# A change to a kernel

A Trainium2 kernel in raw Bass. Each change is traced through the code before it is run; then its result is given, and at the end why.

## The inputs

From the reference program:

~~~python
D_MODEL = 2048
BATCH = 1
SEQ = 256
DEPTH = 1
DEC_BATCH = 8
DEC_SEQ = 4
PAST_LEN = 2048
PAGE_SIZE = 128
MIX_WIDTH = D_MODEL
GLA_WIDTH = MIX_WIDTH // 2
GLA_HEADS = 4
GLA_DV = GLA_WIDTH // GLA_HEADS
GLA_DK = GLA_DV // 2
GLA_GATE_RANK = 16
GLA_TAU = 16.0
GLA_CHUNK = 16
MOBA_WIDTH = MIX_WIDTH - GLA_WIDTH
MOBA_HEADS = 8
MOBA_DH = MOBA_WIDTH // MOBA_HEADS
MOBA_BLOCK = 256
MOBA_TOPK = 3
MOBA_QBLOCK = 16
PEER_HEADS = 8
PEER_NKEYS = 128
PEER_EXPERTS = PEER_NKEYS * PEER_NKEYS
PEER_TOPK = 16
PEER_QDIM = 128
PEER_TOKEN_BLOCK = 128
PLE_DIM = 256
RMS_EPS = 1e-6
IN_WIDTHS = (GLA_HEADS * GLA_DK, GLA_HEADS * GLA_DK, GLA_WIDTH, GLA_WIDTH, GLA_GATE_RANK,
             MOBA_WIDTH, MOBA_WIDTH, MOBA_WIDTH)
IN_TOTAL = sum(IN_WIDTHS)
kernel_name = 'hymba_gla_moba_peer_decode_step'
_drawn_inputs = setup_inputs
def setup_inputs(seed: int = 0) -> dict:
    key = jax.random.key(seed)
    ks = jax.random.split(key, 24)
    n_pages = PAST_LEN // PAGE_SIZE
    n_used = DEC_BATCH * n_pages
    n_phys = n_used + (n_used + 3) // 4
    D = D_MODEL
    gla_k = GLA_HEADS * GLA_DK
    def nrm(k, shape, s=1.0):
        return s * jax.random.normal(k, shape, jnp.float32)
    return {
        'x_prompt': nrm(ks[0], (BATCH, SEQ, D)),
        'x_sample': nrm(ks[1], (DEC_BATCH, DEC_SEQ, D)),
        'cache_k': nrm(ks[2], (DEPTH, n_phys, PAGE_SIZE, MOBA_HEADS, MOBA_DH)),
        'cache_v': nrm(ks[3], (DEPTH, n_phys, PAGE_SIZE, MOBA_HEADS, MOBA_DH)),
        'state_gla': nrm(ks[4], (DEPTH, DEC_BATCH, GLA_HEADS, GLA_DK, GLA_DV)),
        'page_table': jax.random.permutation(ks[5], n_phys)[:n_used].reshape(DEC_BATCH, n_pages).astype(jnp.int32),
        'p_prompt': nrm(ks[6], (DEPTH, BATCH, SEQ, PLE_DIM)),
        'p_sample': nrm(ks[7], (DEPTH, DEC_BATCH, DEC_SEQ, PLE_DIM)),
        'g_mix': 1.0 + nrm(ks[8], (DEPTH, D), 0.1),
        'w_in': nrm(ks[9], (DEPTH, D, IN_TOTAL), D ** -0.5),
        'w_gate_up': nrm(ks[10], (DEPTH, GLA_GATE_RANK, gla_k), GLA_GATE_RANK ** -0.5),
        'b_gate': nrm(ks[11], (DEPTH, gla_k), 0.1),
        'g_gla_out': 1.0 + nrm(ks[12], (DEPTH, GLA_DV), 0.1),
        'w_out': nrm(ks[13], (DEPTH, MIX_WIDTH, D), MIX_WIDTH ** -0.5),
        'g_ffn': 1.0 + nrm(ks[14], (DEPTH, D), 0.1),
        'w_peer_q': nrm(ks[15], (DEPTH, D, PEER_HEADS * PEER_QDIM), D ** -0.5),
        'peer_sub_keys': nrm(ks[16], (DEPTH, PEER_HEADS, 2, PEER_NKEYS, PEER_QDIM // 2), (PEER_QDIM // 2) ** -0.5),
        'peer_u': nrm(ks[17], (DEPTH, PEER_EXPERTS, D), D ** -0.5),
        'peer_v': nrm(ks[18], (DEPTH, PEER_EXPERTS, D), PEER_HEADS ** -0.5),
        'w_ple_gate': nrm(ks[19], (DEPTH, D, D), D ** -0.5),
        'w_ple_proj': nrm(ks[20], (DEPTH, PLE_DIM, D), PLE_DIM ** -0.5),
        'g_final': 1.0 + nrm(ks[21], (D,), 0.1),
    }
def setup_inputs(seed=0):
    import zlib
    import numpy as np
    out = dict(_drawn_inputs(seed))
    spreads = {}
    factors = {}
    for name, (base, spread) in spreads.items():
        noise = np.random.default_rng([zlib.crc32(name.encode()), seed]).standard_normal(out[name].shape)
        drawn = base * np.exp(spread * noise) if base else spread * noise
        out[name] = __import__('jax').numpy.asarray(drawn.astype(out[name].dtype))
    for name, factor in factors.items():
        out[name] = (out[name] * factor).astype(out[name].dtype)
    return out
~~~

## The kernel

This version passes the check below. Parts that the changes do not touch are left out, as marked.

~~~python
from contextlib import ExitStack
import numpy as np
import concourse.bass as bass
from concourse import mybir
F32 = mybir.dt.float32
I32 = mybir.dt.int32
U32 = mybir.dt.uint32
ALU = mybir.AluOpType
ACT = mybir.ActivationFunctionType
AX = mybir.AxisListType
P = 128
D = 2048
KT = D // P
T = 256
DB, TQ = 8, 4
TS = DB * TQ
N = T + TS
PAST, PAGE = 2048, 128
NPG = PAST // PAGE
NBLK = PAST // 256
GH, GDK, GDV = 4, 128, 256
MH, DH = 8, 128
RANK = 16
PH, PK, PKEYS = 8, 16, 128
NEXP = PKEYS * PKEYS
HK = PH * PK
PLE = 256
EPS = 1e-6
NEG = -1e30
LOW = -3e38
SCALE = float(DH) ** -0.5
QG, KG, RG, VG, VM, QM, KM = 0, 4, 8, 16, 24, 32, 40
OT = VG
NIN = 48
NMO = 24
GT3 = (NIN - NMO) // DB
NOUT, NPQ, NPLE = 16, 8, 16
SLOTS = 4
WT = KT * P
WS = WT + KT * RANK
UNITS = 8
NU = 2 * P + TS
LAG = 20
UR, VR = 7, 5
V_AFTER = (1, 2, 1, 2, 1, 3, 3, 3, 3, 2, 2, 0, 0, 0, 0, 0)
LEVELS = (1, 2, 3, 4, 5, 6, 7)
NCONST = 12
class Link:
    def __init__(self, eng, sem):
        self.eng, self.sem, self.n, self.turn, self.per = eng, sem, 0, None, 0
    def count(self):
        return self.n if self.turn is None else self.turn * self.per + self.n
    def __call__(self, ins):
        self.n += 1
        ins.then_inc(self.sem, 1)
        self.eng.wait_ge(self.sem, self.count())
    def enter(self, turn, per):
        self.turn, self.per, self.first = turn, per, self.n
    def leave(self, turns):
        assert self.n - self.first == self.per, (self.n - self.first, self.per)
        self.n = self.first + turns * self.per
        self.turn = None
def program(nc, A, O):
    ctx = ExitStack()
    with ctx:
        def sb(name, shape, dt=F32):
            return ctx.enter_context(nc.sbuf_tensor(name, shape, dt))
        def sem(name):
            return ctx.enter_context(nc.semaphore(name))
# ... lines 70 to 72 left out
        big = sb("big", [P, 28160])
# ... lines 74 to 78 left out
        rstd = sb("rstd", [P, N])
        gmix = sb("gmix", [P, KT])
        gffn = sb("gffn", [P, KT])
        gfin = sb("gfin", [P, KT])
# ... lines 83 to 101 left out
        st = states[:, :, :].rearrange("p s c -> p (s c)")
# ... lines 103 to 126 left out
        cnat = big[:, 0:3 * D].rearrange("p (t c) -> p t c", c=D)
# ... lines 128 to 147 left out
        uring = slot[0:7]
# ... lines 149 to 171 left out
        posf = big[:, r0:r0 + 32].rearrange("p (s k) -> p s k", k=16)
        r0 += 32
        exf = big[:, r0:r0 + 48].rearrange("p (s k) -> p s k", k=16)
        r0 += 48
        iota16 = big[:, r0:r0 + 16]
        assert r0 + 16 <= 28160
        sq1 = proj[:, 0:KT, :]
        sqt = st[:, 0:N]
        assert 2 * D + 512 <= 2 * WS
        pleT = masks[:, :, :].rearrange("p m t -> p (m t)")[:, 0:PLE // P * N].rearrange("p (k n) -> p k n", n=N)
        late0, late1 = (wflat[:, 2 * WS + k * D:2 * WS + (k + 1) * D] for k in range(2))
        pnat = [late1, st[:, 0:D]]
        wple = ([late0, late1, st[:, 0:D]] + [uring[(NU - UR + i) % UR] for i in range(UR)] +
                [cnat[:, 2, :]] + [vring2[(NU - VR + i) % VR] for i in range(VR)])
        assert len(wple) == KT
        emb = big[:, 0:KT * T].rearrange("p (j n) -> p j n", n=T)
        sub_ = subk[:, :, :].rearrange("p h k -> p (h k)")
        gate = [sub_[:, i * T:(i + 1) * T] for i in range(2)]
        sqr = [sub_[:, (2 + i) * T:(3 + i) * T] for i in range(2)]
        sqa = rstd[:, 0:T]
        alike2 = masks[:, :, :].rearrange("p m t -> p (m t)")[:, 2 * N:2 * N + P]
        gfins = wflat[:, 2 * D:2 * D + 512]
        embs = flata[:, 2 * D:2 * D + 512]
        hs, hsT, gates, junk = (prod[:, i * 512:(i + 1) * 512] for i in range(4))
        ssum = small[:, 24:25]
        wz = wring[:, 0, WT:WT + KT * RANK].rearrange("p (k r) -> p k r", r=RANK)
        zT = st[0:RANK, 0:N]
        wgu = st[0:RANK, 512:1024]
        ps = ctx.enter_context(nc.psum_tensor("ps", [P, 8, 512], F32))
        epsc = small[:, 20:21]
        def sems(text):
            return [sem(n) for n in text.split()]
        subk_in = sem("subk_in")
        const_in, x_again, late_in, ple_in = sems("const_in x_again late_in ple_in")
# ... lines 206 to 213 left out
        sq_added, emb_mm, emb_out = sems("sq_added emb_mm emb_out")
# ... lines 215 to 235 left out
        top_done, exp_done, late_idx, u_read, gelu_done, coef_done = sems("top_done exp_done late_idx u_read gelu_done coef_done")
        diag_set, pe_units, yn_out, yt_mm, yt_out = sems("diag_set pe_units yn_out yt_mm yt_out")
        sig_done, gate_done, el_done, sqr_done, ssq_mm, tile_mm = sems("sig_done gate_done el_done sqr_done ssq_mm tile_mm")
# ... lines 239 to 241 left out
        sample_step = sem("sample_step")
        dve_own, act_own, stored, kv_stored, waits_over = sems("dve_own act_own stored kv_stored waits_over")
        HS_OUT, HST_MM, HST_OUT, GATES_MM, GATES_OUT, HS_NEW, HS_SQ, SS_MM, SS_OUT, YS_READY = range(1, 11)
        block = ctx.enter_context(nc.Block())
        TT = [(0, P), (P, P), (T, TS)]
        NG = NPG // 4
        W_OUT, W_PQ = NMO // SLOTS, (NMO + NOUT) // SLOTS
        n_pages = A["kT"].shape[0]
        tile_of = lambda j: min(j // P, 2)
        turns = NU // UNITS
        heads = 2 * PH
        tops = [0, 1]
# ... lines 254 to 258 left out
        def then_plain(eng):
            eng.sem_inc(waits_over, 1)
        @block.sync
        def _(sp):
# ... lines 263 to 269 left out
            def weights(turn, width, src, first):
                for k in range(SLOTS):
                    sp.wait_ge(w_slots_free, (turn + first) * SLOTS + k + 1)
                    sp.dma_start(wring[:, k, 0:width], src[bass.ds(turn * SLOTS + k, 1), :, :]
                                 .rearrange("a p w -> p (a w)")).then_inc(w_in[k], 16)
            def k_pages(b, *groups):
                for g in groups:
                    sp.wait_ge(k_free, b * NG + g + 1)
                    for pg in range(4):
                        page = sp.value_load(pages[0:1, bass.ds(b * NPG + g * 4 + pg, 1)], min_val=0, max_val=n_pages - 1)
                        sp.dma_start(kring[:, (g % 2) * 4 + pg, :, :].rearrange("p h k -> p (h k)"),
                                     A["kT"][bass.ds(page, 1), :, :].rearrange("a p c -> p (a c)")).then_inc(k_in[g % 2], 16)
            def v_pages(b, *pairs):
                for g in pairs:
                    sp.wait_ge(v_free, b * 2 * NG + g + 1)
                    for pg in range(2):
                        page = sp.value_load(pages[0:1, bass.ds(b * NPG + g * 2 + pg, 1)], min_val=0, max_val=n_pages - 1)
                        sp.dma_start(vring[(g % 4) * 2 + pg],
                                     A["v"][bass.ds(page, 1), :, :].rearrange("a p c -> p (a c)")).then_inc(v_in[g % 4], 16)
            def gla_weights(b, j):
                sp.wait_ge(gproj_free, b * GT3 + j + 1)
                sp.dma_start(wring[:, j, 0:WT], A["w_in"][bass.ds(b * GT3 + j, 1), :, :]
                             .rearrange("a p w -> p (a w)")).then_inc(gproj_in[j], 16)
# ... lines 293 to 347 left out
            for h in range(NPQ):
# ... lines 349 to 351 left out
                    sp.wait_ge(query_mm, h - 1)
                sp.dma_start(wring[:, h % 2, 0:WT], A["w_pq"][h, :, :]).then_inc(w_in[h % 2], 16)
                if h == 1:
                    sp.wait_ge(gs_out, 1)
                    sp.dma_start(O["s_prompt"], gsp).then_inc(kv_stored, 16)
            sp.dma_start(pleT, A["pleT"]).then_inc(ple_in, 16)
            sp.wait_ge(top_done, tops.index(heads - 1) + 1)
            for k in range(2):
                sp.dma_start(pnat[k], A["w_pp"][:, k, :]).then_inc(ple_in, 16)
            sp.dma_start(gfins, A["g_fins"]).then_inc(ple_in, 16)
            sp.dma_start(alike2, A["alike"]).then_inc(ple_in, 16)
            for j in range(NPLE):
                if j == 1:
                    sp.wait_ge(emb_mm, NPLE + 1)
                if 3 <= j < 3 + UR:
                    sp.wait_ge(u_read, NU - UR + (j - 3) + 1)
                if j == 3 + UR:
                    sp.wait_ge(u_read, NU)
                if j > 3 + UR:
                    sp.wait_ge(pe_units, NU - VR + (j - 4 - UR) + 1)
                sp.dma_start(wple[j], A["w_ple"][j, :, :]).then_inc(wple_in[j][0], 16)
            for q in range(4):
                sp.wait_ge(y_ready, 4 * q + 4)
                sp.dma_start(O["y"][:, 4 * q:4 * q + 4, :], emb[:, 4 * q:4 * q + 4, :]).then_inc(stored, 16)
            sp.wait_ge(sample_step, YS_READY)
            sp.dma_start(O["y_s"], hs).then_inc(stored, 16)
            sp.wait_ge(stored, 80)
        @block.gpsimd
        def _(pool):
            pool.memset(ones[:, :], 1.0).then_inc(ones_set, 1)
            def state_load(b, par):
                pool.dma_start(gstate[par], A["s0"][bass.ds(b, 1), :, :].rearrange("a p c -> p (a c)")).then_inc(state_in[par], 16)
            def state_store(b, par):
                pool.wait_ge(state_new, b + 1)
                then_plain(pool)
                pool.dma_start(O["s_new"][bass.ds(b, 1), :, :].rearrange("a p c -> p (a c)"), gstate[par]).then_inc(state_out, 16)
                pool.wait_ge(state_out, (b + 1) * 16)
                then_plain(pool)
# ... lines 390 to 399 left out
            def gather_u(j):
                if j < 2 * P and j % PK == 0:
                    pool.wait_ge(top_done, tops.index(j // PK) + 1)
                if j == 2 * P:
                    pool.wait_ge(late_idx, 1)
                if j >= UR:
                    pool.wait_ge(u_read, j - UR + 1)
                then_plain(pool)
                pool.indirect_dma_start(uring[j % UR], None, A["u"],
                                        bass.IndirectOffsetOnAxis(ap=eidx[:, j:j + 1], axis=0)).then_inc(u_in[j % UR], 16)
            def gather_v(j):
                before = j - VR
                if before >= 0:
                    pool.wait_ge(pe_units, before + 1)
                then_plain(pool)
                pool.indirect_dma_start(vring2[j % VR], None, A["vt"],
                                        bass.IndirectOffsetOnAxis(ap=eidx[:, j:j + 1], axis=0)).then_inc(vt_in[j % VR], 16)
# ... lines 417 to 427 left out
        def _(act):
# ... lines 429 to 431 left out
            def root(n):
                act.wait_ge(sum_sq, n)
                act.activation(rstd[:, :], ps[:, 7, 0:N], ACT.Sqrt, bias=epsc, scale=1.0 / D).then_inc(roots, 1)
            def copy_out(i, first, dst):
                for k in range(SLOTS):
                    act.wait_ge(w_slots_free, (i + first) * SLOTS + k + 1 + SLOTS)
                    act.activation(dst[:, bass.ds(i * SLOTS + k, 1), :].rearrange("p a n -> p (a n)"), ps[:, k, 0:N],
                                   ACT.Copy).then_inc(banks_free, 1)
            def values_out(q0):
                for t, (lo, n) in enumerate(TT):
                    for q in range(2):
                        m = 6 * (q0 == 0) + 2 * t + q
                        act.wait_ge(vt_done, m + 1)
                        act.activation(vnat[0:n, t, (q0 + q) * 512:(q0 + q + 1) * 512], ps[0:n, m % 4, :], ACT.Copy).then_inc(vt_out, 1)
            act.wait_ge(eps_set, 1)
            for q in range(4):
                act.wait_ge(x_in[q], 16)
                act.activation(sq1[:, 4 * q:4 * q + 4, :], xT[:, 4 * q:4 * q + 4, :], ACT.Square).then_inc(squares, 1)
            root(1)
            act.wait_ge(z_done, 1)
# ... lines 452 to 464 left out
            def gla_out(b, j):
                act.wait_ge(gproj_free, b * GT3 + j + 1 + GT3)
                act.activation(proj[:, bass.ds(b * GT3 + j, 1), :].rearrange("p a n -> p (a n)"), ps[:, 3, 0:N], ACT.Copy).then_inc(gbank_free, 1)
# ... lines 468 to 487 left out
            def decays(m):
                n = N if m < 2 else T
                act.wait_ge(exps_in, m + 1)
                act.activation(eq[:, :, 0:n], dist_e[:, :, 0:n], ACT.Relu, scale=-1.0)
                own(act.activation(ek[:, :, 0:n], dist_e[:, :, 0:n], ACT.Relu))
                act.activation(eq[:, :, 0:n], eq[:, :, 0:n], ACT.Exp, scale=-1.0)
                act.activation(ek[:, :, 0:n], ek[:, :, 0:n], ACT.Exp, scale=-1.0).then_inc(exps_out, 1)
            def prompt_exps(h):
                s = h % 2
                if h >= 2:
                    act.wait_ge(pq_s, h - 1)
                act.activation(pbias[s], pdist, ACT.Copy, scale=2.0 ** (-8.0 * (h + 1) / MH)).then_inc(pb_done, 1)
                act.wait_ge(pq_s, h + 1)
                for q, (lo, n) in enumerate(((0, P), (P, 2 * P))):
                    act.activation(pprob[s][:, lo:lo + n], pprob[s][:, lo:lo + n], ACT.Exp, bias=small[:, 4 * s + q:4 * s + q + 1],
                                   accum_out=small[:, 8 + 4 * s + q:9 + 4 * s + q]).then_inc(pe_done, 1)
            def prompt_copies(h):
                act.wait_ge(pt_mm, h + 1)
                act.activation(pprobT[h % 2], ps[:, 7, 0:384], ACT.Copy).then_inc(pt_out, 1)
                act.wait_ge(po_mm, h + 1)
                act.activation(proj[:, OT + 8 + h, 0:T], ps[:, 7, 0:T], ACT.Copy).then_inc(po_out, 1)
            act.wait_ge(late_in, 16)
            for m in range(len(LEVELS) + 1):
                decays(m)
                if m == 0:
                    for t, (lo, n) in enumerate(TT):
                        act.wait_ge(kend_t, t + 1)
                        act.activation(kend[0:n, t, :], ps[0:n, 4 + t, :], ACT.Copy).then_inc(kend_out, 1)
                prompt_exps(m)
                if m:
                    prompt_copies(m - 1)
            prompt_copies(MH - 1)
            for h in range(GH):
                act.wait_ge(og_out, 2 * h + 2)
                act.activation(osq[:, 2 * h:2 * h + 2, :], proj[:, OT + 2 * h:OT + 2 * h + 2, :], ACT.Square).then_inc(og_sq, 1)
            for h in range(GH):
                act.wait_ge(og_ssum, h + 1)
# ... lines 525 to 527 left out
            own(act.activation(gsp[:, 0:512], ps[:, 4, :], ACT.Copy))
            act.activation(gsp[:, 512:1024], ps[:, 5, :], ACT.Copy).then_inc(gs_out, 1)
            def query_copied(h):
                act.wait_ge(query_mm, h + 1)
                act.activation(qpT[:, h, :], ps[:, h % 2, 0:N], ACT.Copy).then_inc(query_out, 1)
            def scores_copied(h):
                act.wait_ge(score_mm, h + 1)
                for hf in range(2):
                    act.activation(scores01[:, h, :, hf, :], ps[:, 2 + 2 * (h % 2) + hf, 0:2 * P].rearrange("p (t k) -> p t k", k=P),
                                   ACT.Copy).then_inc(score_out, 1)
            def turned(t):
                for q in range(4):
                    act.wait_ge(cn_mm, 4 * t + q + 1)
                    act.activation(cnat[:, t, q * 512:(q + 1) * 512], ps[:, 4 + q, :], ACT.Copy).then_inc(cn_out, 1)
            def exponentials(head):
                c = slice(head * PK, (head + 1) * PK)
                act.wait_ge(top_done, tops.index(head) + 1)
                act.activation(weight[:, c], topv[:, c], ACT.Exp, bias=negm[:, head:head + 1],
                               accum_out=rsum[:, head:head + 1]).then_inc(exp_done, 1)
            def gelu(turn_):
                c = slice(turn_ * UNITS, (turn_ + 1) * UNITS)
                act.wait_ge(u_read, (turn_ + 1) * UNITS)
                act.activation(ghid[:, c], hid[:, c], ACT.Gelu).then_inc(gelu_done, 1)
            query_copied(0)
# ... lines 552 to 565 left out
            for q in range(4):
                act.wait_ge(score_mm, PH + q + 1)
                act.activation(scores2[:, q // 2, 4 * (q % 2):4 * (q % 2) + 4].rearrange("p a k -> p (a k)"), ps[:, q, :], ACT.Copy).then_inc(score_out, 1)
            turned(2)
            def diagonals(a, b):
                for j in range(a, b):
                    act.wait_ge(coef_done, j // UNITS + 1)
                    if j >= 4:
                        act.wait_ge(pe_units, j - 3)
                    token, n = (ident, P) if j < 2 * P else (fold, TS)
                    act.activation(diag[:, j % 4, 0:n], token[:, :], ACT.Copy, scale=coef[:, j:j + 1]).then_inc(diag_set, 1)
            def natural_out(t):
                act.wait_ge(pe_units, (t + 1) * P)
                for c in range(4):
                    act.activation(ynat[t][:, c * 512:(c + 1) * 512], ps[:, 4 * t + c, :], ACT.Copy).then_inc(yn_out, 1)
            def embedding_out(a, b):
                for j in range(a, b):
                    act.wait_ge(emb_mm, j + 1)
                    act.wait_ge(yt_mm, 1 if j < 8 else 2)
                    act.activation(emb[:, j, :], ps[:, 1 + j % 3, 0:T], ACT.Copy).then_inc(emb_out, 1)
            def square(j):
                act.wait_ge(el_done, j + 1)
                if j >= 2:
                    act.wait_ge(sq_summed, j - 1)
                act.activation(sqr[j % 2], emb[:, j, :], ACT.Square).then_inc(sqr_done, 1)
            for turn_ in range(turns - 2):
                if turn_ >= 2:
                    diagonals((turn_ - 2) * UNITS, (turn_ - 1) * UNITS)
                    if turn_ - 2 == P // UNITS:
                        natural_out(0)
                if turn_ % 2 == 0 and 0 < turn_ < 2 * heads:
                    exponentials(turn_ // 2)
                if turn_ % 2 and 2 <= turn_ // 2 <= PH + 1:
                    exponentials(heads + turn_ // 2 - 2)
                if turn_:
                    gelu(turn_)
            diagonals(2 * P, 2 * P + 4)
            natural_out(1)
            diagonals(2 * P + 4, 2 * P + 8)
            embedding_out(0, 8)
            diagonals(2 * P + 8, 2 * P + 10)
            embedding_out(8, NPLE)
            act.wait_ge(emb_mm, NPLE + 1)
            act.activation(embs, ps[:, 1 + NPLE % 3, :], ACT.Copy).then_inc(emb_out, 1)
            diagonals(2 * P + 10, 2 * P + 12)
            gelu(turns - 2)
            done = 2 * P + 12
            for j in range(NPLE):
                if j == 4:
                    gelu(turns - 1)
                act.wait_ge(tile_mm, j + 1)
                if j >= 2:
                    act.wait_ge(gate_done, j - 1)
                act.activation(gate[j % 2], ps[:, 4 + j % 4, 0:T], ACT.Sigmoid).then_inc(sig_done, 1)
                if j:
                    square(j - 1)
                diagonals(done, min(done + V_AFTER[j], NU))
                done += V_AFTER[j]
                if j == 11:
                    act.wait_ge(pe_units, NU)
                    act.wait_ge(u_read, NU)
                    act.activation(hs, ps[:, 0, :], ACT.Copy).then_inc(sample_step, 1)
                if j == 13:
                    act.wait_ge(sample_step, HST_MM)
                    act.activation(hsT, ps[:, 1, :], ACT.Copy).then_inc(sample_step, 1)
            square(NPLE - 1)
            act.wait_ge(ssq_mm, 1)
            act.activation(rstd[:, 0:T], ps[:, 3, 0:T], ACT.Sqrt, bias=epsc, scale=1.0 / D).then_inc(roots, 1)
            act.wait_ge(sample_step, GATES_MM)
            act.activation(gates, ps[:, 2, :], ACT.Sigmoid).then_inc(sample_step, 1)
            act.wait_ge(sample_step, HS_NEW)
            act.activation(junk, hs, ACT.Square, accum_out=ssum).then_inc(sample_step, 1)
            act.wait_ge(sample_step, SS_MM)
            act.activation(ssum, ps[:, 1, 0:1], ACT.Sqrt, bias=epsc, scale=1.0 / D).then_inc(sample_step, 1)
        @block.tensor
        def _(pe):
# ... lines 642 to 644 left out
            def sum_squares(n):
                pe.wait_ge(sq_added, n)
                pe.matmul(ps[:, 7, 0:N], ones[:, :], rstd[:, :], start=True, stop=True).then_inc(sum_sq, 1)
            def tiles(i, first, rhs, normed_first=None):
                for k in range(SLOTS):
                    pe.wait_ge(w_in[k], (i + first + 1) * 16)
                    pe.wait_ge(banks_free, (i + first) * SLOTS + k + 1)
                    for kt in range(KT):
                        if k == 0 and normed_first is not None:
                            pe.wait_ge(normed, normed_first + kt + 1)
                        mm = pe.matmul(ps[:, k, 0:N], wring[:, k, kt * P:(kt + 1) * P], rhs[:, kt, :],
                                       start=(kt == 0), stop=(kt == KT - 1))
                    mm.then_inc(w_slots_free, 1)
# ... lines 658 to 670 left out
            def turn_values(q0):
                for t, (lo, n) in enumerate(TT):
                    for q in range(2):
                        m = 6 * (q0 == 0) + 2 * t + q
                        if m >= 4:
                            pe.wait_ge(vt_out, m - 3)
                        for f in range(4):
                            mm = pe.transpose(ps[0:n, m % 4, f * P:(f + 1) * P], proj[:, VG + 4 * (q0 + q) + f, lo:lo + n], ident[:, :])
                        mm.then_inc(vt_done, 1)
# ... lines 680 to 695 left out
            def block_sums(b):
                pe.wait_ge(psum_in, b + 1)
                for a in range(2):
                    mm = pe.matmul(ps[0:TS, 2, a:NBLK:2], rowpair[a], psum8[:, 0:NG], start=True, stop=True)
                mm.then_inc(bsum_mm, 1)
            def masks_back(b):
                pe.wait_ge(sel_in, b + 1)
                for a in range(2):
                    mm = pe.matmul(ps[:, 2, 0:NG], torows[:, a * P:(a + 1) * P], s8[:, 40 + a:48:2], start=(a == 0), stop=(a == 1))
                mm.then_inc(sel_mm, 1)
            def row_maxima(b):
                pe.wait_ge(max_in, b + 1)
                for j in range(4):
                    mm = pe.matmul(ps[0:TS, 2, j:j + 1], rowof[j], psum8[:, 4:5], start=True, stop=True)
                mm.then_inc(max_mm, 1)
            def maximum_back(b):
                pe.wait_ge(top_in, b + 1)
                pe.matmul(ps[:, 2, 0:1], torows[:, 2 * P:3 * P], s8[:, 48:49], start=True, stop=True).then_inc(top_mm, 1)
            def turn(b):
                pe.wait_ge(sx_done, 2 * b + 2)
                then_plain(pe)
                for g in range(NG):
                    pe.transpose(ps[:, 4, g * P:(g + 1) * P], sprob[:, g * PAGE:(g + 1) * PAGE], ident[:, :])
                pe.transpose(ps[0:TS, 5, 0:TS], sownp, ident[0:TS, 0:TS]).then_inc(pT_mm, 1)
                pe.matmul(ps[:, 2, 0:1], alike, small[:, 17:18], start=True, stop=False)
                pe.matmul(ps[:, 2, 0:1], torows[:, 2 * P:3 * P], small[0:TS, 19:20], start=False, stop=True).then_inc(den_mm, 1)
            def gla_tile(b, j, second):
                if not second:
                    pe.wait_ge(gproj_in[j], (b + 1) * 16)
                    pe.wait_ge(gbank_free, b * GT3 + j + 1)
                for kt in range(KT // 2 * second, KT // 2 * (1 + second)):
                    mm = pe.matmul(ps[:, 3, 0:N], wring[:, j, kt * P:(kt + 1) * P], aT[:, kt, :],
                                   start=(kt == 0), stop=(kt == KT - 1))
                if second:
                    mm.then_inc(gproj_free, 1)
# ... lines 731 to 748 left out
            def own_heads(b):
                pe.wait_ge(so_out, 2 * b + 2)
                pe.wait_ge(sot_out, b + 1)
                for h in range(MH):
                    mm = pe.matmul(ps[:, 1, TS + h * TQ:TS + (h + 1) * TQ], so[:, h * DH:(h + 1) * DH], fold[:, h * TQ:(h + 1) * TQ], start=True, stop=True)
                mm.then_inc(sot_mm, 1)
# ... lines 755 to 772 left out
                def early(b):
                    if following > 1:
                        pages_scores(b + 2, 0)
                    if following > 0:
                        block_sums(b + 1)
# ... lines 778 to 806 left out
            def request_state(b):
                pe.wait_ge(state_in[b % 2], (b // 2 + 1) * 16)
                pe.wait_ge(vb_done, b + 1)
                if b:
                    pe.wait_ge(state_new, b)
                for j in range(8):
                    pe.matmul(ps[:, 3, j * TQ:(j + 1) * TQ], gstate[b % 2][:, (j // 2) * GDV + (j % 2) * P:(j // 2) * GDV + (j % 2 + 1) * P],
                              qe[:, j // 2, b * TQ:(b + 1) * TQ], start=True, stop=True)
                for h in range(GH):
                    mm = pe.matmul(ps[:, 4 + h // 2, (h % 2) * GDV:(h % 2 + 1) * GDV], kend[0:TS, 2, h * P:(h + 1) * P],
                                   vb[b % 2][:, h * GDV:(h + 1) * GDV], start=True, stop=True)
                mm.then_inc(state_mm, 1)
            def prompt_scores(h):
                if h:
                    pe.wait_ge(pq_s, h)
                pe.matmul(ps[:, 6, 0:P], proj[:, QM + h, 0:P], proj[:, KM + h, 0:P], start=True, stop=True)
                pe.matmul(ps[:, 6, P:3 * P], proj[:, QM + h, P:T], proj[:, KM + h, 0:T], start=True, stop=True).then_inc(pq_mm, 1)
# ... lines 824 to 871 left out
            def out_half(k, half):
                for kt in range(8 * half, 8 * half + 8):
                    if not half:
                        pe.wait_ge(og_done, kt + 1)
                    mm = pe.matmul(ps[:, k, 0:N], wring[:, k, kt * P:(kt + 1) * P], proj[:, OT + kt, :], start=(kt == 8), stop=(kt == 7))
                if not half:
                    mm.then_inc(w_slots_free, 1)
# ... lines 879 to 892 left out
            def query_tile(h):
                pe.wait_ge(w_in[h % 2], (NMO + NOUT) // SLOTS * 16 + (h // 2 + 1) * 16)
                if h >= 2:
                    pe.wait_ge(query_out, h - 1)
                for kt in range(KT):
                    if h == 0:
                        pe.wait_ge(normed, KT + kt + 1)
                    mm = pe.matmul(ps[:, h % 2, 0:N], wring[:, h % 2, kt * P:(kt + 1) * P], aT[:, kt, :], start=(kt == 0), stop=(kt == KT - 1))
                mm.then_inc(query_mm, 1)
            def head_scores(h):
                pe.wait_ge(query_out, h + 1)
                if h == 1:
                    pe.wait_ge(cn_out, 4)
                if h >= 2:
                    pe.wait_ge(score_out, 2 * h - 2)
                for t in range(2):
                    for hf in range(2):
                        rows = slice(64 * hf, 64 * hf + 64)
                        mm = pe.matmul(ps[:, 2 + 2 * (h % 2) + hf, t * P:(t + 1) * P], qpT[rows, h, t * P:(t + 1) * P],
                                       subk[rows, h, :], start=True, stop=True)
                mm.then_inc(score_mm, 1)
            def sample_scores():
                pe.wait_ge(score_out, 2 * PH)
                for q in range(4):
                    for f in range(4):
                        h, hf = 4 * (q % 2) + f, q // 2
                        rows = slice(64 * hf, 64 * hf + 64)
                        for c in range(4):
                            mm = pe.matmul(ps[c * TS:(c + 1) * TS, q, f * P:(f + 1) * P], qpT[rows, h, T:N], subk[rows, h, :],
                                           start=True, stop=True, tile_position=(64 * hf, c * TS), skip_group_check=True)
                    mm.then_inc(score_mm, 1)
# ... lines 924 to 952 left out
            pe.wait_ge(cn_out, 12)
            def embedding(a, b):
                for j in range(a, b):
                    if j >= 3:
                        pe.wait_ge(emb_out, j - 2)
                    for kt in range(2):
                        mm = pe.matmul(ps[:, 1 + j % 3, 0:T], pnat[kt][:, j * P:(j + 1) * P], pleT[:, kt, 0:T], start=(kt == 0), stop=(kt == 1))
                    mm.then_inc(emb_mm, 1)
            def sample_embedding():
                pe.wait_ge(emb_out, NPLE - 2)
                for kt in range(2):
                    for c in range(4):
                        mm = pe.matmul(ps[c * TS:(c + 1) * TS, 1 + NPLE % 3, :], pleT[:, kt, T:N], pnat[kt][:, c * 512:(c + 1) * 512],
                                       start=(kt == 0), stop=(kt == 1), tile_position=(0, c * TS), skip_group_check=True)
                mm.then_inc(emb_mm, 1)
            def back(t):
                pe.wait_ge(yn_out, 4 * t + 4)
                for kt in range(KT):
                    mm = pe.transpose(ps[:, 4 * t + kt // 4, (kt % 4) * P:(kt % 4 + 1) * P], ynat[t][:, kt * P:(kt + 1) * P], ident[:, :])
                mm.then_inc(yt_mm, 1)
            def prompt_rows(a, b):
                for j in range(a, b):
                    t = j // P
                    pe.wait_ge(diag_set, j + 1)
                    pe.wait_ge(vt_in[j % VR], (j // VR + 1) * 16)
                    for c in range(4):
                        mm = pe.matmul(ps[:, 4 * t + c, :], diag[:, j % 4, :], vring2[j % VR][:, c * 512:(c + 1) * 512],
                                       start=(j % P == 0), stop=(j % P == P - 1), skip_group_check=True)
                    mm.then_inc(pe_units, 1)
            def sample_residual():
                pe.wait_ge(yt_out, 1)
                for f in range(4):
                    for c in range(4):
                        pe.matmul(ps[c * TS:(c + 1) * TS, 0, f * P:(f + 1) * P], xT[:, 4 * c + f, T:N], ident[:, :],
                                  start=(f == 0), stop=False, tile_position=(0, c * TS), skip_group_check=True)
            def sample_rows(a, b):
                for j in range(a, b):
                    pe.wait_ge(diag_set, j + 1)
                    pe.wait_ge(vt_in[j % VR], (j // VR + 1) * 16)
                    for c in range(4):
                        mm = pe.matmul(ps[c * TS:(c + 1) * TS, 0, :], diag[:, j % 4, 0:TS], vring2[j % VR][:, c * 512:(c + 1) * 512],
                                       start=False, stop=(j == NU - 1), tile_position=(0, c * TS), skip_group_check=True)
                    mm.then_inc(pe_units, 1)
            def gate_tile(j):
                pe.wait_ge(*wple_in[j])
                if j >= 4:
                    pe.wait_ge(sig_done, j - 3)
                for kt in range(KT):
                    mm = pe.matmul(ps[:, 4 + j % 4, 0:T], wple[j][:, kt * P:(kt + 1) * P], xT[:, kt, 0:T], start=(kt == 0), stop=(kt == KT - 1))
                mm.then_inc(tile_mm, 1)
            prompt_rows(0, P + UNITS)
            back(0)
            prompt_rows(P + UNITS, 2 * P)
            sample_residual()
            sample_rows(2 * P, 2 * P + 4)
            back(1)
            sample_rows(2 * P + 4, 2 * P + 5)
            pe.wait_ge(ple_in, 16 * 5)
            embedding(0, 8)
            sample_rows(2 * P + 5, 2 * P + 7)
            embedding(8, NPLE)
            sample_embedding()
            sample_rows(2 * P + 7, 2 * P + 9)
            pe.wait_ge(yt_out, 2)
            pe.wait_ge(emb_out, NPLE + 1)
            done = 2 * P + 9
            for j in range(NPLE):
                gate_tile(j)
                sample_rows(done, done + V_AFTER[j])
                done += V_AFTER[j]
                if j == 12:
                    pe.wait_ge(sample_step, HS_OUT)
                    for f in range(4):
                        mm = pe.transpose(ps[:, 1, f * P:(f + 1) * P], hs[:, f * P:(f + 1) * P], ident[:, :])
                    mm.then_inc(sample_step, 1)
            pe.wait_ge(sample_step, HST_OUT)
            for kt in range(KT):
                h_ = hsT[:, (kt % 4) * P + (kt // 4) * TS:(kt % 4) * P + (kt // 4 + 1) * TS]
# ... lines 1031 to 1034 left out
            mm.then_inc(sample_step, 1)
            pe.wait_ge(sq_summed, NPLE)
            pe.matmul(ps[:, 3, 0:T], ones[:, :], sqa, start=True, stop=True).then_inc(ssq_mm, 1)
            pe.wait_ge(sample_step, HS_SQ)
            pe.matmul(ps[:, 1, 0:1], alike2, ssum, start=True, stop=True).then_inc(sample_step, 1)
        @block.vector
        def _(dve):
            own = Link(dve, dve_own)
            dve.memset(epsc, EPS).then_inc(eps_set, 1)
            def normalise(n, src, dst, gain, then):
                dve.wait_ge(roots, n)
                own(dve.reciprocal(rstd[:, :], rstd[:, :]))
                for kt in range(KT):
                    dve.scalar_tensor_tensor(out=dst[:, kt, :], in0=src[:, kt, :], scalar=gain[:, kt:kt + 1],
                                             in1=rstd[:, :], op0=ALU.mult, op1=ALU.mult).then_inc(then, 1)
            def add_square(x_):
                own(dve.tensor_tensor(sqt, x_, x_, ALU.mult))
                own(dve.tensor_tensor(rstd[:, :], rstd[:, :], sqt, ALU.add))
# ... lines 1053 to 1082 left out
            def queries(b):
                dve.tensor_copy(qpad.rearrange("p (h x) -> p h x", x=TS + TQ)[:, :, 0:TQ],
                                proj[:, QM:QM + MH, bass.ds(T + b * TQ, TQ)]).then_inc(qp_done, 1)
# ... lines 1086 to 1118 left out
            def heads_out(b):
                dve.wait_ge(sot_mm, b + 1)
                dve.tensor_copy(proj[:, OT + 8:OT + 16, bass.ds(T + b * TQ, TQ)],
                                ps[:, 1, TS:2 * TS].rearrange("p (h t) -> p h t", t=TQ)).then_inc(sot_out, 1)
# ... lines 1123 to 1141 left out
            def distances(m):
                B = 2 << m
                n = N if m < 2 else T
                blocks = lambda a: a.rearrange("p (c x) -> p c x", x=B)
                for h in range(GH):
                    src = blocks(cumb[:, h, 0:n])
                    ins = dve.tensor_tensor(blocks(dist_e[:, h, 0:n]), src, src[:, :, B // 2 - 1:B // 2].broadcast_to([P, n // B, B]), ALU.subtract)
                ins.then_inc(exps_in, 1)
            def decayed(m):
                n = N if m < 2 else T
                dve.wait_ge(exps_out, m + 1)
                dve.tensor_tensor(qs[:, :, 0:n], proj[:, QG:QG + 4, 0:n], eq[:, :, 0:n], ALU.mult)
                dve.tensor_tensor(ks[:, :, 0:n], proj[:, KG:KG + 4, 0:n], ek[:, :, 0:n], ALU.mult).then_inc(lev_in, 1)
                dve.wait_ge(lev_in, m + 2)
# ... lines 1156 to 1174 left out
            def own_values(b):
                dve.tensor_scalar(vb[b % 2], vnat[0:TS, 2, 0:1024], tokb[:, b:b + 1], None, ALU.mult).then_inc(vb_done, 1)
            def request_state(b):
                dve.wait_ge(state_mm, b + 1)
                dve.tensor_copy(proj[:, OT:OT + 8, T + b * TQ:T + (b + 1) * TQ], ps[:, 3, 0:8 * TQ].rearrange("p (j t) -> p j t", t=TQ))
                for h in range(GH):
                    s_ = gstate[b % 2][:, h * GDV:(h + 1) * GDV]
                    ins = dve.scalar_tensor_tensor(out=s_, in0=s_, scalar=ebend[:, h, b:b + 1],
                                                   in1=ps[:, 4 + h // 2, (h % 2) * GDV:(h % 2 + 1) * GDV], op0=ALU.mult, op1=ALU.add)
                ins.then_inc(state_new, 1)
            def prompt_scores(h):
                s = h % 2
                dve.wait_ge(pb_done, h + 1)
                dve.wait_ge(pq_mm, h + 1)
                if h >= 2:
                    dve.wait_ge(pt_mm, h - 1)
                own(dve.scalar_tensor_tensor(out=pprob[s], in0=ps[:, 6, 0:384], scalar=SCALE, in1=pbias[s], op0=ALU.mult, op1=ALU.add))
                dve.tensor_reduce(small[:, 4 * s:4 * s + 1], pprob[s][:, 0:P], AX.X, ALU.max, negate=True)
                dve.tensor_reduce(small[:, 4 * s + 1:4 * s + 2], pprob[s][:, P:3 * P], AX.X, ALU.max, negate=True).then_inc(pq_s, 1)
            def prompt_probabilities(h):
                s = h % 2
                dve.wait_ge(pe_done, 2 * h + 2)
                own(dve.reciprocal(small[:, 8 + 4 * s:10 + 4 * s], small[:, 8 + 4 * s:10 + 4 * s]))
                dve.tensor_scalar(pprob[s][:, 0:P], pprob[s][:, 0:P], small[:, 8 + 4 * s:9 + 4 * s], None, ALU.mult)
                dve.tensor_scalar(pprob[s][:, P:3 * P], pprob[s][:, P:3 * P], small[:, 9 + 4 * s:10 + 4 * s], None, ALU.mult).then_inc(pp_done, 1)
# ... lines 1200 to 1267 left out
            def top_lists(head):
                scores = scores01[:, head % PH, head // PH] if head < heads else scores2[:, :, head - heads]
                own(dve.tensor_copy(two, scores))
                then_plain(dve)
                top16([two[:, s] for s in range(2)], [half[:, s] for s in range(2)], [halfi[:, s] for s in range(2)])
                own(dve.tensor_copy(halff, halfi))
            def top_pairs(head):
# ... lines 1275 to 1293 left out
                own(dve.scalar_tensor_tensor(out=exf[:, 2], in0=exf[:, 0], scalar=float(PKEYS), in1=exf[:, 1], op0=ALU.mult, op1=ALU.add))
                dve.tensor_copy(eidx[:, column:column + PK], exf[:, 2]).then_inc(top_done, 1)
            def weights_of(head):
                c = slice(head * PK, (head + 1) * PK)
                dve.wait_ge(exp_done, exps.index(head) + 1)
                own(dve.reciprocal(rsum[:, head:head + 1], rsum[:, head:head + 1]))
                own(dve.tensor_scalar(weight[:, c], weight[:, c], rsum[:, head:head + 1], None, ALU.mult))
            def coefficients(turn_):
                c = slice(turn_ * UNITS, (turn_ + 1) * UNITS)
                dve.wait_ge(gelu_done, turn_ + 1)
                dve.tensor_tensor(coef[:, c], weight[:, c], ghid[:, c], ALU.mult).then_inc(coef_done, 1)
            def dots(a, b):
                for j in range(a, b):
                    dve.wait_ge(u_in[j % UR], (j // UR + 1) * 16)
                    if j:
                        dve.wait_ge(u_read, j)
                    dve.tensor_tensor_reduce(prod, uring[j % UR], cnat[:, tile_of(j), :], 1.0, 0.0, ALU.mult, ALU.add,
                                             hid[:, j:j + 1]).then_inc(u_read, 1)
            def quarters(x):
                for g in range(1, 4):
                    part = slice(TS * g, TS * g + TS)
                    ins = dve.tensor_copy(x[part, 2 * P:2 * P + TS], x[part, 2 * P + TS * g:2 * P + TS * g + TS])
                return ins
            def add_back(t):
                lo, n = TT[t]
                dve.wait_ge(yt_mm, t + 1)
                for q in range(4):
                    x_ = xT[:, 4 * q:4 * q + 4, lo:lo + n]
                    ins = dve.tensor_tensor(x_, x_, ps[:, 4 * (t % 2) + q, :].rearrange("p (k n) -> p k n", n=P)[:, :, 0:n], ALU.add)
                ins.then_inc(yt_out, 1)
            dve.wait_ge(score_out, 2)
            top_lists(0)
            top_pairs(0)
            dve.wait_ge(cn_out, 4)
            for i in range(heads):
# ... lines 1329 to 1346 left out
                dots(j0 + 10, j0 + 14)
                if rest:
                    top_pairs(heads + i - 1)
                if 2 <= i <= PH + 1:
                    weights_of(heads + i - 2)
                if i == PH + 1:
                    dve.wait_ge(top_done, len(tops) - (heads - 2 - i))
                    quarters(eidx).then_inc(late_idx, 1)
                    own(quarters(weight))
                    add_back(0)
                dots(j0 + 14, j0 + 16)
            def gated(j):
                e_ = emb[:, j, :]
                if j == 0:
                    dve.wait_ge(emb_out, NPLE)
                dve.wait_ge(sig_done, j + 1)
                dve.tensor_tensor(e_, e_, gate[j % 2], ALU.mult).then_inc(gate_done, 1)
                dve.wait_ge(gate_done, j + 1)
                dve.tensor_tensor(e_, e_, xT[:, j, 0:T], ALU.add).then_inc(el_done, 1)
                if j:
                    square_added(j - 1)
            def square_added(j):
                dve.wait_ge(sqr_done, j + 1)
                if j == 0:
                    dve.tensor_copy(sqa, sqr[0]).then_inc(sq_summed, 1)
                else:
                    dve.wait_ge(sq_summed, j)
                    dve.tensor_tensor(sqa, sqa, sqr[j % 2], ALU.add).then_inc(sq_summed, 1)
            dots(2 * P, 2 * P + 4)
            coefficients(2 * heads - 1)
            dots(2 * P + 4, 2 * P + 12)
            coefficients(2 * heads)
            dots(2 * P + 12, 2 * P + 20)
            coefficients(2 * heads + 1)
            add_back(1)
            dots(2 * P + 20, 2 * P + 28)
            coefficients(2 * heads + 2)
            dots(2 * P + 28, NU)
            for j in range(3):
                gated(j)
            coefficients(2 * heads + 3)
            for j in range(3, NPLE):
                gated(j)
            square_added(NPLE - 1)
            dve.wait_ge(roots, 3)
            own(dve.reciprocal(rstd[:, 0:T], rstd[:, 0:T]))
            for j in range(NPLE):
                dve.scalar_tensor_tensor(out=emb[:, j, :], in0=emb[:, j, :], scalar=gfin[:, j:j + 1], in1=rstd[:, 0:T],
                                         op0=ALU.mult, op1=ALU.mult).then_inc(y_ready, 1)
            dve.wait_ge(emb_out, NPLE + 1)
            dve.wait_ge(sample_step, HST_MM)
            dve.wait_ge(sample_step, GATES_OUT)
            own(dve.tensor_tensor(gates, gates, embs, ALU.mult))
            dve.tensor_tensor(hs, hs, gates, ALU.add).then_inc(sample_step, 1)
            dve.wait_ge(sample_step, SS_OUT)
            own(dve.reciprocal(ssum, ssum))
            dve.scalar_tensor_tensor(out=hs, in0=hs, scalar=ssum, in1=gfins, op0=ALU.mult, op1=ALU.mult).then_inc(sample_step, 1)
def _weight_tiles(w):
    r, c = w.shape
    return w.reshape(r // P, P, c // P, P).transpose(2, 1, 0, 3).reshape(c // P, P, -1)
def _features(x):
    return x.T.reshape(-1, P, x.shape[0]).transpose(1, 0, 2)
def _constants():
# ... lines 1410 to 1414 left out
    row_slope, row_q = np.repeat(slope, TQ)[:, None], np.tile(np.arange(TQ), MH)[:, None]
# ... lines 1416 to 1435 left out
def kernel(**inputs):
# ... lines 1437 to 1474 left out
    A = {k[3:]: nc.dram_tensor(k, v.shape, mybir.dt.from_np(v.dtype), kind="ExternalInput").ap() for k, v in arrays.items()}
    O = {k: nc.dram_tensor("out_" + k, list(v), F32, kind="ExternalOutput").ap() for k, v in outs.items()}
# ... lines 1477 to 1487 left out
~~~

## The check

Each version is built for the chip and then run in the instruction-level simulator with its race detector on. The run must end, and the outputs must be finite and agree with the reference within bounds. A version can fail by a data race, a semaphore race, a deadlock, NaN or inf, wrong values, a read of memory that it has not written, or a refusal by the build. The simulator fills memory that was never written with NaN and refuses most reads of bytes that still belong to an earlier tile. The race detector takes semaphore waits and drains, with what follows from them, as order. Queue order serves between TensorE's matmuls and transposes, except in the row-tile case below; on another engine it does not order a compute instruction's write after an earlier compute instruction's read, whatever the distance. It also counts as data races, when nothing orders them, two engines on one PSUM bank and 32-partition quadrant, reads included; two matmuls from different row tiles of one tiling mode into one bank and quadrant; and two Pool instructions in which different Q7 cores both read or both write the same 16 partitions, the cores being counted from each operand's start partition. A wait on an engine's compute instruction covers its earlier compute instructions. Most reads of SBUF or PSUM bytes last written under another tensor's name are refused, padding included.

## Change 1, to the kernel above

~~~diff
--- before.py
+++ after.py
@@ -42,7 +42,8 @@
 NU = 2 * P + TS
 LAG = 20
 UR, VR = 7, 5
-V_AFTER = (1, 2, 1, 2, 1, 3, 3, 3, 3, 2, 2, 0, 0, 0, 0, 0)
+V_AFTER = (2, 2, 2, 2, 2, 3, 3, 3, 3, 3, 2, 0, 0, 0, 0, 0)
+EMB_AT = (26, 28, 30, 32)
 LEVELS = (1, 2, 3, 4, 5, 6, 7)
 NCONST = 12
 class Link:
@@ -181,10 +182,10 @@
         pleT = masks[:, :, :].rearrange("p m t -> p (m t)")[:, 0:PLE // P * N].rearrange("p (k n) -> p k n", n=N)
         late0, late1 = (wflat[:, 2 * WS + k * D:2 * WS + (k + 1) * D] for k in range(2))
         pnat = [late1, st[:, 0:D]]
-        wple = ([late0, late1, st[:, 0:D]] + [uring[(NU - UR + i) % UR] for i in range(UR)] +
+        wple = ([late1, st[:, 0:D], cnat[:, 1, :]] + [uring[(NU - UR + i) % UR] for i in range(UR)] +
                 [cnat[:, 2, :]] + [vring2[(NU - VR + i) % VR] for i in range(VR)])
         assert len(wple) == KT
-        emb = big[:, 0:KT * T].rearrange("p (j n) -> p j n", n=T)
+        emb = [r.rearrange("p (j n) -> p j n", n=T) for r in (cnat[:, 0, :], late0)]
         sub_ = subk[:, :, :].rearrange("p h k -> p (h k)")
         gate = [sub_[:, i * T:(i + 1) * T] for i in range(2)]
         sqr = [sub_[:, (2 + i) * T:(3 + i) * T] for i in range(2)]
@@ -361,8 +362,10 @@
             sp.dma_start(gfins, A["g_fins"]).then_inc(ple_in, 16)
             sp.dma_start(alike2, A["alike"]).then_inc(ple_in, 16)
             for j in range(NPLE):
-                if j == 1:
+                if j == 0:
                     sp.wait_ge(emb_mm, NPLE + 1)
+                if j == 2:
+                    sp.wait_ge(yt_mm, 2)
                 if 3 <= j < 3 + UR:
                     sp.wait_ge(u_read, NU - UR + (j - 3) + 1)
                 if j == 3 + UR:
@@ -372,7 +375,7 @@
                 sp.dma_start(wple[j], A["w_ple"][j, :, :]).then_inc(wple_in[j][0], 16)
             for q in range(4):
                 sp.wait_ge(y_ready, 4 * q + 4)
-                sp.dma_start(O["y"][:, 4 * q:4 * q + 4, :], emb[:, 4 * q:4 * q + 4, :]).then_inc(stored, 16)
+                sp.dma_start(O["y"][:, 4 * q:4 * q + 4, :], emb[q // 2][:, 4 * (q % 2):4 * (q % 2) + 4, :]).then_inc(stored, 16)
             sp.wait_ge(sample_step, YS_READY)
             sp.dma_start(O["y_s"], hs).then_inc(stored, 16)
             sp.wait_ge(stored, 80)
@@ -581,13 +584,14 @@
             def embedding_out(a, b):
                 for j in range(a, b):
                     act.wait_ge(emb_mm, j + 1)
-                    act.wait_ge(yt_mm, 1 if j < 8 else 2)
-                    act.activation(emb[:, j, :], ps[:, 1 + j % 3, 0:T], ACT.Copy).then_inc(emb_out, 1)
+                    act.wait_ge(yt_mm, 1)
+                    act.wait_ge(top_done, len(tops))
+                    act.activation(emb[j // 8][:, j % 8, :], ps[:, 1 + j % 3, 0:T], ACT.Copy).then_inc(emb_out, 1)
             def square(j):
                 act.wait_ge(el_done, j + 1)
                 if j >= 2:
                     act.wait_ge(sq_summed, j - 1)
-                act.activation(sqr[j % 2], emb[:, j, :], ACT.Square).then_inc(sqr_done, 1)
+                act.activation(sqr[j % 2], emb[j // 8][:, j % 8, :], ACT.Square).then_inc(sqr_done, 1)
             for turn_ in range(turns - 2):
                 if turn_ >= 2:
                     diagonals((turn_ - 2) * UNITS, (turn_ - 1) * UNITS)
@@ -597,21 +601,22 @@
                     exponentials(turn_ // 2)
                 if turn_ % 2 and 2 <= turn_ // 2 <= PH + 1:
                     exponentials(heads + turn_ // 2 - 2)
+                if turn_ in EMB_AT:
+                    q = EMB_AT.index(turn_)
+                    embedding_out(4 * q, 4 * q + 4)
+                    if q == 3:
+                        act.wait_ge(emb_mm, NPLE + 1)
+                        act.activation(embs, ps[:, 1 + NPLE % 3, :], ACT.Copy).then_inc(emb_out, 1)
                 if turn_:
                     gelu(turn_)
             diagonals(2 * P, 2 * P + 4)
             natural_out(1)
             diagonals(2 * P + 4, 2 * P + 8)
-            embedding_out(0, 8)
-            diagonals(2 * P + 8, 2 * P + 10)
-            embedding_out(8, NPLE)
-            act.wait_ge(emb_mm, NPLE + 1)
-            act.activation(embs, ps[:, 1 + NPLE % 3, :], ACT.Copy).then_inc(emb_out, 1)
-            diagonals(2 * P + 10, 2 * P + 12)
-            gelu(turns - 2)
-            done = 2 * P + 12
+            done = 2 * P + 8
             for j in range(NPLE):
-                if j == 4:
+                if j == 2:
+                    gelu(turns - 2)
+                if j == 5:
                     gelu(turns - 1)
                 act.wait_ge(tile_mm, j + 1)
                 if j >= 2:
@@ -1002,20 +1007,23 @@
                 mm.then_inc(tile_mm, 1)
             prompt_rows(0, P + UNITS)
             back(0)
-            prompt_rows(P + UNITS, 2 * P)
+            done = P + UNITS
+            for q, turn_ in enumerate(EMB_AT):
+                prompt_rows(done, (turn_ - 1) * UNITS - 4)
+                done = (turn_ - 1) * UNITS - 4
+                if q == 0:
+                    pe.wait_ge(ple_in, 16 * 5)
+                    pe.wait_ge(yt_out, 1)
+                embedding(4 * q, 4 * q + 4)
+            sample_embedding()
+            prompt_rows(done, 2 * P)
             sample_residual()
             sample_rows(2 * P, 2 * P + 4)
             back(1)
             sample_rows(2 * P + 4, 2 * P + 5)
-            pe.wait_ge(ple_in, 16 * 5)
-            embedding(0, 8)
-            sample_rows(2 * P + 5, 2 * P + 7)
-            embedding(8, NPLE)
-            sample_embedding()
-            sample_rows(2 * P + 7, 2 * P + 9)
             pe.wait_ge(yt_out, 2)
             pe.wait_ge(emb_out, NPLE + 1)
-            done = 2 * P + 9
+            done = 2 * P + 5
             for j in range(NPLE):
                 gate_tile(j)
                 sample_rows(done, done + V_AFTER[j])
@@ -1356,7 +1364,7 @@
                     add_back(0)
                 dots(j0 + 14, j0 + 16)
             def gated(j):
-                e_ = emb[:, j, :]
+                e_ = emb[j // 8][:, j % 8, :]
                 if j == 0:
                     dve.wait_ge(emb_out, NPLE)
                 dve.wait_ge(sig_done, j + 1)
@@ -1391,7 +1399,7 @@
             dve.wait_ge(roots, 3)
             own(dve.reciprocal(rstd[:, 0:T], rstd[:, 0:T]))
             for j in range(NPLE):
-                dve.scalar_tensor_tensor(out=emb[:, j, :], in0=emb[:, j, :], scalar=gfin[:, j:j + 1], in1=rstd[:, 0:T],
+                dve.scalar_tensor_tensor(out=emb[j // 8][:, j % 8, :], in0=emb[j // 8][:, j % 8, :], scalar=gfin[:, j:j + 1], in1=rstd[:, 0:T],
                                          op0=ALU.mult, op1=ALU.mult).then_inc(y_ready, 1)
             dve.wait_ge(emb_out, NPLE + 1)
             dve.wait_ge(sample_step, HST_MM)
~~~

### Trace

**Step 1. Hunks in order.**
- Constants: `V_AFTER` redistributed; new `EMB_AT = (26, 28, 30, 32)`.
- Buffers: `wple[0..2]` become `late1`, `st[:, 0:D]`, `cnat[:, 1, :]`. `emb` becomes two views, over `cnat[:, 0, :]` and `late0`.
- SP: the `emb_mm` wait moves from j=1 to j=0; a new `yt_mm` 2 wait is added at j=2. The stores to `y` use the split `emb`.
- ACT: `embedding_out` waits `yt_mm` 1 and all of `top_done`; `square` uses the split index.
- ACT main loop: embedding copies move into turns 26 to 32. In the tail, `done` starts at 2P+8, `gelu(turns - 2)` moves to j=2 and `gelu(turns - 1)` moves from j=4 to j=5.
- PE: embedding matmuls (banks 1 to 3) move among the prompt rows; the tail starts at 2P+5.
- DVE: `gated` and the final scaling use the split `emb`; nothing else on DVE changes.

**Step 2. Row counts.** NU = 288 and turns = 36. The new `V_AFTER` sums to 10 + 15 + 2 = 27.
PE starts at 256+5, so 5+27 = 32 and it ends at 288 exactly.
ACT starts at 256+8. Offsets after each j are 10, 12, 14, 16, 18, 21, 24, 27, 30, 33. The `min(..., NU)` caps j=9 at 288, and j=10 gives `range(289, 288)`, which is empty. The counts close.

**Step 3. Embedding copies against prompt rows: can ACT and PE block each other?** At turn 26 ACT first does diagonals 192 to 199. The last waits `pe_units` 199-3 = 196. PE runs `prompt_rows` up to (26-1)*8-4 = 196, which supplies 196 units, and then goes to `embedding(0, 4)`. There j=3 waits `emb_out` 1, which ACT supplies in `embedding_out(0, 4)` of the same turn.
Turn 28: the diagonals end at 215 and need 212, and PE stops at 212. Turn 32: the last diagonal 247 needs 244, and PE stops at 244. `sample_embedding` waits `emb_out` 14, which ACT gives within `embedding_out(12, 16)`. Turn 32 lies inside `range(34)`. This closes.

**Step 4. PSUM banks 1 to 3.** These hold the transposed tile-0 result until DVE's `add_back(0)`. PE waits `yt_out` 1 before the first embedding matmul. Prompt rows of tile 1 use banks 4 to 7 and `sample_residual` uses bank 0, so no bank is shared with ACT's reads. Reuse of a bank three embeddings later waits `emb_out`, j-2. Before the tail, PE waits `emb_out` 17 and `yt_out` 2, so the gate tiles in banks 4 to 7 come after `add_back(1)`. The j=12 transposes into bank 1 also follow those waits.

**Step 5. The new `emb` storage.** `cnat[:, 0, :]` has 2048 columns, which is 8 × 256. Among its readers are `dots` for j < 128 on DVE. The last `top_done` is raised on DVE no later than the `late_idx` block in iteration i=9, where a wait covers all of `top_done`. `weights_of` and tile-0 dots up to 127 belong to i ≤ 7. Where exactly in iterations 8 and 9 the last increment stands is partly in left-out lines, but the final list comes with those heads.
`late0` is covered by the same wait to the extent the printed lines show its older contents.

**Step 6. `wple[0..2]`.** `late1` and `st[:, 0:D]` are `pnat`, read by the embedding matmuls. The `emb_mm` 17 wait at j=0 covers both. `cnat[:, 1, :]` is read by tile-1 dots. `yt_mm` 2 comes after `yn_out` 8, which needs `pe_units` 256, and those rest on `diag_set`, `coef_done`, `gelu_done` and so `u_read` 256. That chain closes the overwrite.

**Step 7. Moved `gelu(turns - 2)`.** `coefficients(34)` on DVE waits `gelu_done` 35. ACT issues `gelu(34)` at j=2 and needs `u_read` 280, reached in `dots(2 * P + 20, 2 * P + 28)` before the wait.
Is anything before j=2 on ACT dependent on DVE work beyond it? At j=1, `square(0)` waits `el_done` 1, from `gated(0)`. On DVE `gated(0)` stands after `coefficients(2 * heads + 2)`, which is `coefficients(34)`, and that waits `gelu_done` 35. ACT issues `gelu(34)` only at j=2, after `square(0)`.
So ACT at j=1 sits in `act.wait_ge(el_done, j + 1)` with value 1, while DVE sits in `dve.wait_ge(gelu_done, turn_ + 1)` with value 35.

**Step 8. Can `gelu_done` reach 35 otherwise?** The main loop runs turns 0 to 33 with `if turn_: gelu(turn_)`; turn 0 belongs to left-out text. Each `gelu` increments by one, so 34 is the count before `gelu(34)`. The exact turn waits in `coefficients` fit one increment per turn. In the old code `gelu(turns - 2)` stood before the j loop, so `square(0)` was reached with 35 already raised. The order on each engine's queue is program order, and ACT and DVE are strict FIFO by the Trainium skill's TensorE page, so neither can skip its wait.

**Step 9. Moved `gelu(turns - 1)`.** This has the same shape. `coefficients(2 * heads + 3)` waits `gelu_done` 36 and stands between `gated(2)` and `gated(3)`. ACT's `square(3)` at j=4 waits `el_done` 4, from `gated(3)`, but `gelu(35)` now comes at j=5. The old position, j=4 ahead of `square(3)`, met it. This is a second cycle, and it would stand even if the first were absent.

**Step 10. Effect on the others.** PE's later gate tiles wait on `sig_done`, and sample rows wait `diag_set`, which ACT no longer raises. SP waits on `y_ready`, which never comes. The run cannot end.

**Step 11. Weighing.** The storage moves and PSUM reuse close on printed waits, apart from older contents in left-out lines. The cycle of step 7 holds on every schedule: ACT waits for `gated(0)`, DVE waits for `gelu(34)`, and each stands behind the other. Step 9 adds a second cycle of the same kind. The forecast is a run that stops in the tail with ACT and DVE waiting on each other.

Verdict before the run: it deadlocks (chance of passing: 3 in 100).

### Result

The version deadlocked.

~~~text
DeadlockException: Deadlock detected!
simulate(): machine quiescent with 6 timeline(s) still parked — deadlock:
  Core 0: SP waits for DVE, DVE waits for ACT, ACT waits for PE, PE waits for SP.
  The program has branches, so an instruction said to be still to come may never run.
  Core 0: SP is stuck at I-1870 (DMACopy, kernel.py:361): top_done (Sem219) is 23 and must be >= 24. DVE I-14211 (TensorCopy, kernel.py:1303) would add 1, but comes 78 instructions after I-14114, where DVE is stuck.
  Core 0: DVE is stuck at I-14114 (TensorTensor, kernel.py:1312): gelu_done (Sem223) is 26 and must be >= 27. ACT I-5980 (Activation, kernel.py:553) would add 1, but comes 9 instructions after I-5965, where ACT is stuck; 9 more instructions would add to it.
  Core 0: ACT is stuck at I-5965 (EventSemaphore, just before kernel.py:589): emb_mm (Sem130) is 0 and must be >= 1. PE I-9917 (Matmult, kernel.py:964) would add 1, but comes 2 instructions after I-9915, where PE is stuck; 16 more instructions would add to it.
  Core 0: PE is stuck at I-9915 (EventSemaphore, just before kernel.py:964): ple_in (Sem104) is 16 and must be >= 80. SP I-1870 (DMACopy, kernel.py:361) would add 16, but SP is stuck at it; 3 more instructions would add to it.
  Core 0: PL is stuck at I-4100 (EventSemaphore, just before kernel.py:418): pe_units (Sem226) is 196 and must be >= 197. PE I-9930 (Matmult, kernel.py:984) would add 1, but comes 13 instructions after I-9915, where PE is stuck; 91 more instructions would add to it.
~~~

## Trying a fix

SP waits for `top_done` 24 before loading `pnat` and has 23. DVE, which raises it 78 instructions later, waits in `coefficients(26)` for `gelu_done` 27. ACT's `gelu(26)` stands behind `embedding_out(0, 4)`, which needs `emb_mm` 1; PE waits first for `ple_in` 80 and has 16. `EMB_AT` beginning at 26 closes this ring. SP's wait must stay: likely `pnat` covers scores still needed. Embedding must begin where `top_done` 24 already holds: turn 30, after `exponentials(15)`, which waits for it without any embedding. Turns 30 to 33 fit `range(turns - 2)`. The ring hides steps 7 and 9: `square(0)` at j=1 precedes `gelu(34)`, and `square(3)` at j=4 precedes `gelu(35)`, so those move to j=1 and j=4.

~~~diff
--- before.py
+++ after.py
@@ -44,5 +44,5 @@
 UR, VR = 7, 5
 V_AFTER = (2, 2, 2, 2, 2, 3, 3, 3, 3, 3, 2, 0, 0, 0, 0, 0)
-EMB_AT = (26, 28, 30, 32)
+EMB_AT = (30, 31, 32, 33)
 LEVELS = (1, 2, 3, 4, 5, 6, 7)
 NCONST = 12
@@ -615,7 +615,7 @@
             done = 2 * P + 8
             for j in range(NPLE):
-                if j == 2:
+                if j == 1:
                     gelu(turns - 2)
-                if j == 5:
+                if j == 4:
                     gelu(turns - 1)
                 act.wait_ge(tile_mm, j + 1)
~~~

At turn 30 ACT has already met `top_done` 24, so SP can fill `ple_in`. PE stops at rows 228, 236, 244 and 252, exactly what ACT's last diagonals at turns 30 to 33 need. Both tail gelus now precede the squares whose DVE inputs depend on them, and the row counts stay 288. The remaining risk is the left-out Pool order, which may need more `pe_units`, or a race over the moved `emb` storage. Chance of passing: 85 in 100.

The patched version passed the check.

The run confirms that the patched build ends with no race and right values (it was not run on a chip); neither moved `gelu` was tested alone. The patch cures the ring and adds no wait. Embedding groups now stand one turn apart instead of two and start four turns later, and each tail `gelu` moves up one tile. What `pnat` covers was a guess at left-out lines. That embedding "must begin" at turn 30 was not shown: the printed lines show that turn 30 is late enough, while left-out lines decide whether an earlier turn after 26 would serve.

## Why change 1 failed

An engine's queue does not pass an unmet wait, which follows from the code: work moved up brings its own waits and those of its loads. Before the change, the embedding came only after the turns, and both tail `gelu` calls stood ahead of the squares that depend on them. A chip would hang too, since the debugging page of the Trainium skill lists unsatisfiable waits as a cause.

The trace in hindsight. The forecast of a deadlock was right, but by another cause first: steps 7 and 9 found real later cycles, which no run showed, while the run stopped at turn 26. Step 3, "This closes", skipped `pe.wait_ge(ple_in, 16 * 5)`. It also skipped `act.wait_ge(top_done, len(tops))` in `embedding_out`, which at turn 26 would hold ACT behind DVE even with `ple_in` filled. Step 5, "a wait covers all of `top_done`", is false: at i=9 it asks 24 - 5 = 19. "`weights_of` ... belong to i ≤ 7" is false: the printed call runs to i=9 at least. The message also refutes "no later than the `late_idx` block in iteration i=9" and "the final list comes with those heads": the last increment comes after `coefficients` for turn 26. Step 10, "SP waits on `y_ready`", is false: in that case SP stops at `u_read` 285, with 284 reached. Step 11, "stops in the tail", is false, and so is "holds on every schedule": the ring at turn 26 keeps every run from reaching the cycle of step 7.

To carry over. When work moves earlier in one engine's queue, follow every wait it brings, including the loads that feed it on another queue, back to the last increment needed, and check that this increment does not stand behind something the moved work now precedes.
